# A change to a kernel

A Trainium2 kernel in Tile. Each change is traced through the code before it is run; then its result is given, and at the end why.

## The inputs

From the reference program:

~~~python
D_MODEL = 1024
BATCH = 1
SEQ = 256
DEPTH = 2
EPS = 1e-6
A_HEADS = 8
A_DHEAD = 64
A_QK = A_HEADS * 2 * A_DHEAD
A_V = A_HEADS * 2 * A_DHEAD
Q_BLOCK = 128
M_HEADS = 8
M_DQK = 64
M_DV = 128
M_QK = M_HEADS * M_DQK
M_V = M_HEADS * M_DV
CONV_K = 4
CHUNK = 64
F_BIAS_OFFSET = 3.0
D_FF = 2816
FFN_SCALE = 0.5
SPLIT_SIZES = [A_QK, A_QK, A_V, M_QK, M_QK, M_V, M_V, M_HEADS, M_HEADS, 2 * D_MODEL]
SPLIT_IDX = [int(v) for v in np.cumsum(SPLIT_SIZES)[:-1]]
C_IN = int(sum(SPLIT_SIZES))
kernel_name = "hybrid_diffattn_mlstm_macaron"
_drawn_inputs = setup_inputs
def setup_inputs(seed: int = 0) -> dict:
    key = jax.random.key(seed)
    ks = iter(jax.random.split(key, 32))
    L = DEPTH
    def nrm(shape, scale):
        return scale * jax.random.normal(next(ks), shape, jnp.float32)
    def gain(shape):
        return 1.0 + nrm(shape, 0.05)
    return {
        "x": nrm((BATCH, SEQ, D_MODEL), 1.0),
        "ffn1_norm_pre": gain((L, D_MODEL)),
        "ffn1_w_gu": nrm((L, D_MODEL, 2 * D_FF), D_MODEL ** -0.5),
        "ffn1_w_down": nrm((L, D_FF, D_MODEL), D_FF ** -0.5),
        "ffn1_norm_post": gain((L, D_MODEL)),
        "mix_norm_pre": gain((L, D_MODEL)),
        "w_in": nrm((L, D_MODEL, C_IN), D_MODEL ** -0.5),
        "attn_lam_q1": nrm((L, A_DHEAD), 0.1),
        "attn_lam_k1": nrm((L, A_DHEAD), 0.1),
        "attn_lam_q2": nrm((L, A_DHEAD), 0.1),
        "attn_lam_k2": nrm((L, A_DHEAD), 0.1),
        "attn_norm_w": gain((L, 2 * A_DHEAD)),
        "conv_w": nrm((L, CONV_K, 2 * M_QK), CONV_K ** -0.5),
        "conv_b": nrm((L, 2 * M_QK), 0.02),
        "igate_b": nrm((L, M_HEADS), 0.1),
        "fgate_b": F_BIAS_OFFSET + nrm((L, M_HEADS), 0.5),
        "mlstm_norm_w": gain((L, M_HEADS, M_DV)),
        "w_proj_a": nrm((L, A_V, D_MODEL), A_V ** -0.5),
        "w_proj_m": nrm((L, M_V, D_MODEL), M_V ** -0.5),
        "gate_b": nrm((L, 2 * D_MODEL), 0.01),
        "w_out": nrm((L, D_MODEL, D_MODEL), D_MODEL ** -0.5),
        "mix_norm_post": gain((L, D_MODEL)),
        "ffn2_norm_pre": gain((L, D_MODEL)),
        "ffn2_w_gu": nrm((L, D_MODEL, 2 * D_FF), D_MODEL ** -0.5),
        "ffn2_w_down": nrm((L, D_FF, D_MODEL), D_FF ** -0.5),
        "ffn2_norm_post": gain((L, D_MODEL)),
    }
def setup_inputs(seed=0):
    import zlib
    import numpy as np
    out = dict(_drawn_inputs(seed))
    spreads = {}
    factors = {'attn_lam_q2': 3.45, 'conv_b': 3.218, 'igate_b': 64.0, 'gate_b': 8.0}
    for name, (base, spread) in spreads.items():
        noise = np.random.default_rng([zlib.crc32(name.encode()), seed]).standard_normal(out[name].shape)
        drawn = base * np.exp(spread * noise) if base else spread * noise
        out[name] = __import__('jax').numpy.asarray(drawn.astype(out[name].dtype))
    for name, factor in factors.items():
        out[name] = (out[name] * factor).astype(out[name].dtype)
    return out
~~~

## The kernel

This version passes the check below. Parts that the changes do not touch are left out, as marked.

~~~python
import heapq
import math
from contextlib import ExitStack
import concourse.bass as bass
import concourse.tile as tile
from concourse import mybir
from concourse.masks import make_identity
from concourse._compat import with_exitstack
F32 = mybir.dt.float32
F32R = mybir.dt.float32r
BF16 = mybir.dt.bfloat16
AF = mybir.ActivationFunctionType
ALU = mybir.AluOpType
AX = mybir.AxisListType
P = 128
D = 1024
KD = D // P
T = 2
FF = 2816
FC = 256
NCH = FF // FC
H = 8
EPS = 1e-6
NEG = -1e30
RAW_BUFS = 5
W_BUFS = 8
MM_NS = 216
TR_NS = 107
WARM0 = 5
WARM1 = 4
AHEAD = 4
# ... lines 32 to 38 stand in the diff
WAIT_XT1 = 2700
WAIT_XT2 = 0
WAIT_MT = 2500
WAIT_HIDDEN = 3200
WAIT_TURN = 5500
WAIT_GATE0 = 2500
WAIT_GATE1 = 9000
WAIT_GATE2 = 7000
WAIT_PROB0 = 3700
WAIT_PROB = 4500
WAIT_PROBT = 2500
WAIT_YA = 4000
WAIT_CONV = 1500
WAIT_NUM = 3200
WAIT_YM = 3800
ATT_AT0 = 0
ATT_AT1 = 600
ATT_STEP0 = 7200
ATT_STEP1 = 7200
REC_AT0 = 1500
REC_AT1 = 500
REC_STEP0 = 7000
REC_STEP1 = 7000
COLS = 49
class WeightStream:
    def __init__(self, nc, raw, hi, lo):
        self.nc, self.raw_pool, self.hi, self.lo = nc, raw, hi, lo
        self.items, self.index, self.left, self.raws, self.done = [], {}, [], {}, {}
        self.loads, self.needs, self.paces = [], [], []
        self.loaded = self.split = self.retired = self.free = 0
        self.last = 0
        self.free = RAW_BUFS
    def _load(self, src, dims, pool=None):
        self.loads.append((src, dims, pool))
        return len(self.loads) - 1
    def _item(self, key, dims, uses, before, after=None, pace=PACE):
        if key is not None:
            self.index[key] = len(self.items)
        self.items.append((dims, before, after))
# ... lines 78 to 124 stand in the diff
        return flat.rearrange(f"p ({' '.join(names)}) -> p {' '.join(names)}", **dict(zip(names, dims)))
    def load_to(self, n):
        while self.loaded < min(n, len(self.loads)):
            i = self.loaded
            src, dims, pool = self.loads[i]
            if pool is None:
# ... lines 131 to 138 stand in the diff
            self.loaded += 1
    def split_parts(self, parts):
        nc = self.nc
        i = self.split
        dims, before, after = self.items[i]
        m = math.prod(dims)
        self.load_to(self.needs[i])
        raw = before()
        if raw is not None:
            hi = self.hi.tile([P, D], F32R, tag="whi", name=f"whi{i}")
            lo = self.lo.tile([P, D], F32R, tag="wlo", name=f"wlo{i}")
            for at in range(0, m, m // parts):
                c = slice(at, at + m // parts)
                nc.scalar.copy(hi[:, c], raw[:, c])
# ... lines 153 to 158 stand in the diff
        self.split += 1
        self.load_to(self.needs[i] + LOADS_AHEAD)
    def split_to(self, n):
        while self.split < min(n, len(self.items)):
            for _ in self.split_parts(1):
                pass
    def tick(self, now):
        while self.retired < self.split and self.left[self.retired] <= 0:
            self.retired += 1
        if self.split < min(self.retired + W_BUFS, len(self.items)) and now >= self.last + self.paces[self.split]:
            self.split_to(self.split + 1)
            self.last = now
    def get(self, key, used):
        i = self.index[key]
        self.split_to(i + 1)
        self.left[i] -= used
        return self.done[i]
class Flow:
    def __init__(self, weights):
        self.now, self.heap, self.count, self.weights = 0, [], 0, weights
    def spawn(self, gen, wait=0):
        task = [False]
        self._push(wait, gen, task)
        return task
    def _push(self, wait, gen, task):
        heapq.heappush(self.heap, (self.now + wait, self.count, gen, task))
        self.count += 1
    def step(self):
        ready, _, gen, task = heapq.heappop(self.heap)
        self.now = max(self.now, ready)
        try:
            cost, wait = next(gen)
        except StopIteration:
            task[0] = True
            return
        self.now += cost
        self._push(wait, gen, task)
    def ran(self, n):
        self.now += MM_NS * n
        while self.heap and self.heap[0][0] <= self.now:
            self.step()
        self.weights.tick(self.now)
    def need(self, *tasks):
        while not all(t[0] for t in tasks):
            self.step()
@with_exitstack
def kernel_body(ctx: ExitStack, tc: tile.TileContext, I, out):
    nc = tc.nc
    x_in = I["x"]
    L = I["w_in"].shape[0]
    ctx.enter_context(tc.manual_schedule(engines={mybir.EngineType.PE}))
    const = ctx.enter_context(tc.tile_pool(name="const", bufs=1))
    big = ctx.enter_context(tc.tile_pool(name="big", bufs=13))
    xtp = ctx.enter_context(tc.tile_pool(name="xtp", bufs=1))
    raw_pool = ctx.enter_context(tc.tile_pool(name="raw", bufs=RAW_BUFS))
    hi_pool = ctx.enter_context(tc.tile_pool(name="whi", bufs=W_BUFS))
    lo_pool = ctx.enter_context(tc.tile_pool(name="wlo", bufs=W_BUFS))
    w4 = ctx.enter_context(tc.tile_pool(name="w4", bufs=4))
    wb = ctx.enter_context(tc.tile_pool(name="wb", bufs=2))
    w2 = ctx.enter_context(tc.tile_pool(name="w2", bufs=4))
    w1 = ctx.enter_context(tc.tile_pool(name="w1", bufs=6))
    sm = ctx.enter_context(tc.tile_pool(name="sm", bufs=3))
    acc = ctx.enter_context(tc.tile_pool(name="acc", bufs=4, space=bass.MemoryType.PSUM))
    mm = ctx.enter_context(tc.tile_pool(name="mm", bufs=2, space=bass.MemoryType.PSUM))
    tr = ctx.enter_context(tc.tile_pool(name="tr", bufs=2, space=bass.MemoryType.PSUM))
# ... lines 224 to 251 stand in the diff
    GLM, GLA = [("gl", 2), ("gl", 3)], [("gl", 0), ("gl", 1)]
    SHAPES = {"va": (4, 256), "vg": (3, 272)}
    def add_chunk(l, c):
        w = I["w_in"][l].rearrange("(k p) c -> p k c", p=P)
        nk, n = SHAPES.get(c[0], (2, 512))
        for k in range(0, KD, nk):
            kk = min(nk, KD - k)
            ks = slice(k, k + kk)
            if c[0] == "vg":
                src = [(w[:, ks, 2304:2560], (slice(None), slice(0, 256))),
                       (w[:, ks, 6144:6160], (slice(None), slice(256, 272)))]
            else:
                at = 2048 if c[0] == "va" else C0[c[0]] + 512 * c[1]
                src = [(w[:, ks, at:at + n], ())]
            W.add((l, "in", c, k // nk), src, (kk, n))
    def add_proj(l, n):
        for k in range(KD):
            W.add((l, n, k), [(I[n][l, k * P:(k + 1) * P, :], ())], (D,))
    for l in range(L):
        add_ffn(l, 1)
        for c in CHUNKS + GLM:
            add_chunk(l, c)
        add_proj(l, "w_proj_a")
        for c in GLA:
            add_chunk(l, c)
        add_proj(l, "w_proj_m")
        add_proj(l, "w_out")
        add_ffn(l, 2)
    x = const.tile([P, T, D], F32, name="x")
    first_row = const.tile([KD, P], F32, name="first_row")
    def x_half(t, hh):
        s = slice(512 * hh, 512 * hh + 512)
        nc.sync.dma_start(out=x[:, t, s], in_=x_in[0, t * P:(t + 1) * P, s])
    nc.scalar.dma_start(out=first_row, in_=I["ffn1_norm_pre"][0].rearrange("(k p) -> k p", p=P))
    x_half(0, 0)
    idle = w1.tile([P, 384], F32, tag="w1", name="idle")
    nc.vector.memset(idle, 0.0)
    W.load_to(2)
    x_half(1, 0)
    x_half(0, 1)
    W.load_to(3)
    x_half(1, 1)
    W.load_to(5)
    ident = const.tile([P, P], F32, name="ident")
    make_identity(nc, ident)
    nhalf = const.tile([P, 16], F32, name="nhalf")
    nc.gpsimd.memset(nhalf, -0.5)
    qmask = const.tile([P, P], F32, name="qmask")
    nc.gpsimd.memset(qmask, 0.0)
    nc.gpsimd.affine_select(out=qmask, in_=qmask, compare_op=ALU.is_ge, fill=NEG, base=0,
                            pattern=[[-1, P]], channel_multiplier=1)
    smask = const.tile([P, P], F32, name="smask")
    nc.gpsimd.memset(smask, 0.0)
    nc.gpsimd.affine_select(out=smask, in_=smask, compare_op=ALU.is_ge, fill=NEG, base=0,
                            pattern=[[1, P]], channel_multiplier=-1)
    econst = const.tile([P, 16], F32, name="econst")
    nc.gpsimd.memset(econst, math.e)
    ones_h = const.tile([H, 256], F32, name="ones_h")
    nc.gpsimd.memset(ones_h, 1.0)
    sel = const.tile([32 + H, H], F32R, name="sel")
    cols = const.tile([P, L * COLS], F32, name="cols")
    lamn = const.tile([P, L], F32, name="lamn")
    gbias = const.tile([P, L, 2 * H], F32, name="gbias")
    def small_operands():
        nc.vector.tensor_tensor(sel, ident[0:32 + H, 0:H], ident[0:32 + H, 32:32 + H], op=ALU.add)
        rows = w1.tile([L * COLS, P], F32, tag="w1", name="rows")
        lamv = [w1.tile([P, 4, 64], F32, tag="w1", name=f"lamv{l}") for l in range(L)]
        for l in range(L):
# ... lines 320 to 326 left out
            for j, n in enumerate(("attn_lam_q1", "attn_lam_k1", "attn_lam_q2", "attn_lam_k2")):
# ... lines 328 to 330 left out
        nc.tensor.transpose(out=pc[:, :L * COLS], in_=rows, identity=ident[:L * COLS, :L * COLS])
        nc.vector.tensor_copy(cols, pc[:, :L * COLS])
        for l in range(L):
# ... lines 334 to 344 left out
            nc.vector.scalar_tensor_tensor(lamn[:, l:l + 1], ex[:, 1:2], -lam_init, ex[:, 0:1],
                                           op0=ALU.add, op1=ALU.subtract)
        yield 107, 0
    def row(ap, nm, after):
        b = wb.tile([P, D], F32, tag="wb", name=nm)
        nc.gpsimd.tensor_copy(b[:, 0:1], after)
        nc.sync.dma_start(out=b, in_=ap.partition_broadcast(P))
        return b
    def split_out(dst_h, dst_l, src, ns):
        nc.scalar.copy(dst_h, src)
        yield 0, 250 + ns
        nc.vector.tensor_tensor(dst_l, src, dst_h.bitcast(F32), op=ALU.subtract)
    def columns_split_out(dst_h, dst_l, src, w, nm):
        s = w2.tile([P, 4, P], F32, tag="w2", name=nm)
        nc.vector.tensor_tensor(s, src, w.unsqueeze(2).broadcast_to([P, 4, P]), op=ALU.mult)
        yield 0, 800
        yield from split_out(dst_h, dst_l, s, 480)
    def scaled_split_out(dst_h, dst_l, src, w):
        nc.scalar.activation(dst_h, src, AF.Copy, scale=w)
        yield 0, 800
        nc.vector.scalar_tensor_tensor(dst_l, src, w, dst_h.bitcast(F32), op0=ALU.mult, op1=ALU.subtract)
    def new_xT(t, nm):
        return tuple(xtp.tile([P, KD, P], F32R, tag=f"xT{p}{t}", name=f"{nm}{p}{t}") for p in "hl")
    def transposes(src, g, nm):
        pt = tr.tile([P, 4, P], F32, tag="tr", name=f"{nm}p{g}")
        for j in range(4):
            k = 4 * g + j
            nc.tensor.transpose(out=pt[:, j, :], in_=src[:, k * P:(k + 1) * P], identity=ident)
        return pt
    def transposed(src, xT, nm):
        pts = []
        for g in range(2):
            pts.append(transposes(src, g, nm))
            yield 4 * TR_NS, 200 + WAIT_XT2
            nc.scalar.copy(xT[0][:, 4 * g:4 * g + 4, :], pts[g])
        for g in range(2):
            yield 0, 400
            hi = xT[0][:, 4 * g:4 * g + 4, :]
            nc.vector.tensor_tensor(xT[1][:, 4 * g:4 * g + 4, :], pts[g], hi.bitcast(F32), op=ALU.subtract)
    def squares(src, scale, nm, halves):
        ss = sm.tile([P, 2], F32, tag="ss", name=f"{nm}_ss")
        for hh in halves:
            junk = w2.tile([P, 512], BF16, tag="junk", name=f"{nm}_j{hh}", bufs=2)
            nc.scalar.activation(junk, src[:, 512 * hh:512 * hh + 512], AF.Square, scale=scale,
                                 accum_out=ss[:, hh:hh + 1])
        return ss
    def rsqrt(dst, ss, eps, nm):
        v = sm.tile([P, 1], F32, tag="rv", name=f"{nm}_v")
        nc.gpsimd.tensor_scalar(v, ss[:, 0:1], ss[:, 1:2], eps, op0=ALU.add, op1=ALU.add)
# ... lines 394 to 397 left out
    class Sublayer:
# ... lines 399 to 403 left out
        def begin(self):
            self.post = self.pre = None
            if self.pre_row is not None:
                self.rt = sm.tile([P, T], F32, tag="rt", name=f"{self.nm}rt", bufs=2)
                self.xT, self.tasks, self.rests = [None] * T, [None] * T, [[True]] * T
        def load(self, after):
            self.post = row(self.post_row, f"{self.nm}post", after)
            if self.pre_row is not None:
                self.pre = row(self.pre_row, f"{self.nm}pre", after)
        def prepare(self, t):
            self.yw = w4.tile([P, D], F32, tag="w4", name=f"{self.nm}yw{t}")
# ... lines 415 to 420 left out
        def finish(self, t):
# ... lines 422 to 425 left out
            def update(s):
                nc.vector.scalar_tensor_tensor(x[:, t, s], yw[:, s], r, x[:, t, s], op0=ALU.mult, op1=ALU.add)
            if self.pre is None:
# ... lines 429 to 432 left out
            xw = w4.tile([P, D], F32, tag="w4", name=f"{self.nm}xw{t}")
            xT = new_xT(t, f"{self.nm}xT")
            def task():
                yield 0, WAIT_RMS
                for s in hs:
                    update(s)
                    nc.vector.tensor_tensor(xw[:, s], x[:, t, s], self.pre[:, s], op=ALU.mult)
                yield 0, WAIT_XT1 if t else WAIT_XT
                if t == 1:
                    W.tick(W.last + PACE)
                yield from transposed(xw, xT, f"{self.nm}xT{t}")
                inverse_rms(t, self.rt, f"{self.nm}n{t}")
            self.xT[t] = xT
            self.tasks[t] = self.rests[t] = flow.spawn(task())
            W.last = flow.now + HOLD
    def mm3(ps, s, w, first, last):
        sh, sl = s
        wh, wl = w
        nc.tensor.matmul(ps, lhsT=sh, rhs=wh, start=first, stop=False)
        flow.ran(1)
        nc.tensor.matmul(ps, lhsT=sh, rhs=wl, start=False, stop=False)
        flow.ran(1)
        nc.tensor.matmul(ps, lhsT=sl, rhs=wh, start=False, stop=last)
        flow.ran(1)
    def new_y(nm):
        return [acc.tile([P, 512], F32, tag="acc", name=f"{nm}_{hh}") for hh in range(2)]
    def dense(y, s, w, first, last, halves=(0, 1)):
        for hh in halves:
            c = slice(512 * hh, 512 * hh + 512)
            mm3(y[hh], s, (w[0][:, c], w[1][:, c]), first, last)
    def dense_tail(ys, n, ks, operand, weights, prepare, half, finish):
        for t in range(T):
            prepare(t)
            for hh in range(2):
                for k in ks:
                    dense(ys[t], operand(t, k), weights(k, 512), k == 0, k == n - 1, (hh,))
                half(t, ys[t][hh], hh)
            finish(t)
    def turns(c, ahead):
        all_k, head, rest = range(KD), range(ahead), range(ahead, KD)
        if c == 0:
            return [(0, 0, all_k), (0, 1, head), (1, 0, all_k)] if ahead else [(0, 0, all_k), (1, 0, all_k)]
        return [(0, 0, rest if c == 1 else all_k), (1, 0, all_k)]
    def new_ps(nm, ks):
        pool, tag = (mm, "mm") if len(ks) == KD else (acc, "acc")
        return pool.tile([P, 512], F32, tag=tag, name=nm)
    def ffn(l, n, sub_in, so):
        hT = {}
        tasks = {}
        def hidden(c, t, ps, rt):
            sg = w1.tile([P, FC], F32, tag="w1", name=f"sg{l}{n}_{c}_{t}")
            nc.scalar.activation(sg, ps[:, 0:FC], AF.Silu, scale=rt)
            yield 0, 600
            hh = w1.tile([P, FC], F32, tag="w1", name=f"hh{l}{n}_{c}_{t}")
            nc.vector.scalar_tensor_tensor(hh, ps[:, FC:], rt, sg, op0=ALU.mult, op1=ALU.mult)
            yield 0, WAIT_HIDDEN
            pt = tr.tile([P, 2, P], F32, tag="tr", name=f"hp{l}{n}_{c}_{t}")
            for j in range(2):
                nc.tensor.transpose(out=pt[:, j, :], in_=hh[:, j * P:(j + 1) * P], identity=ident)
            yield 2 * TR_NS, 200
            yield from split_out(hT[c][0][:, t], hT[c][1][:, t], pt, 264)
        pss = {}
        S = {}
        def new_hT(c):
# ... lines 497 to 515 stand in the diff
                yield 0, 1500
        def two_chunks(c):
            flow.need(summed)
            key = (l, n, "gu", c)
            x = {f"a{t + 1}{i + 1}": [[sub_in.xT[t][p][:, 2 * k + i, :] for k in range(4)] for p in range(2)]
                 for t in range(T) for i in range(2)}
            for name in S:
                x[name] = [[S[name][:, p, k, :] for k in range(4)] for p in range(2)]
            def product(a, b):
                ps = mm.tile([P, 512], F32, tag="mm", name=f"{a}{l}{n}_{c}")
                for k in range(4):
                    m, h = divmod(k, 2)
                    w = [z[:, h, :] for z in W.get((key, b, m), 512)]
                    mm3(ps, (x[a][0][k], x[a][1][k]), w, k == 0, k == 3)
                return ps
            def room(nm):
                return w2.tile([P, 512], F32, tag="w2", name=f"{nm}{l}{n}_{c}")
            def ready(cc, t, ps):
                if cc not in hT:
                    new_hT(cc)
                tasks[cc, t] = flow.spawn(hidden(cc, t, ps, sub_in.rt[:, t:t + 1]))
            def add(out, ps, other):
                nc.vector.tensor_tensor(out, ps, other, op=ALU.add)
            c11, u2, u3, c22 = (room(nm) for nm in ("c11", "u2", "u3", "c22"))
            nc.scalar.copy(c11, product("a11", "11"))
            add(u2, product("s2", "t2"), c11)
            add(c11, product("a12", "21"), c11)
            ready(c, 0, c11)
            add(u3, product("s3", "t3"), u2)
            p5 = product("s1", "t1")
            add(c22, p5, u3)
            ready(c + 1, 1, c22)
            add(u2, p5, u2)
            add(u3, product("a22", "t4"), u3)
            ready(c, 1, u3)
            add(u2, product("s4", "22"), u2)
            ready(c + 1, 0, u2)
        def gu(c, t, ks):
            flow.need(sub_in.tasks[t])
            xh, xl = sub_in.xT[t]
            if ks[0] == 0:
                pss[c, t] = new_ps(f"gu{l}{n}_{c}_{t}", ks)
            for k in ks:
                w = [p[:, k % 2].rearrange("p g f -> p (g f)") for p in W.get((l, n, "gu", c, k // 2), 2 * FC)]
                mm3(pss[c, t], (xh[:, k, :], xl[:, k, :]), w, k == 0, k == KD - 1)
            if ks[-1] == KD - 1:
                flow.need(sub_in.rests[t])
                if t == 0:
                    new_hT(c)
                tasks[c, t] = flow.spawn(hidden(c, t, pss.pop((c, t)), sub_in.rt[:, t:t + 1]))
        def operand(t, k):
            c, j = divmod(k, 2)
            flow.need(tasks[c, t])
# ... lines 569 to 585 stand in the diff
                        dense(ys[t], operand(t, k), weights(k, D), k == 0, False)
            if c == 0:
                ys = [new_y(f"y{l}{n}_{t}") for t in range(T)]
            if c == 3:
                so.load(hT[2][0][:, 0, 0, 0:1].bitcast(F32))
        dense_tail(ys, 2 * NCH, range(2 * NCH - 4, 2 * NCH), operand, weights, so.prepare,
                   lambda t, y, hh: so.half(t, y, hh, 1.0 / 16.0), so.finish)
    def mix(l, sub_in, so):
        cb = l * COLS
        rt = sub_in.rt
        rq = sm.tile([P, T], F32, tag="rq", name=f"rq{l}", bufs=2)
        rh = sm.tile([P, T], F32, tag="rh", name=f"rh{l}", bufs=2)
        pss = {}
        def columns(c, t, ks, handle):
            nk, n = SHAPES.get(c[0], (2, 512))
            flow.need(sub_in.tasks[t])
            xh, xl = sub_in.xT[t]
            if ks[0] == 0:
                pss[c, t] = new_ps(f"in{l}_{c[0]}{c[1]}_{t}", ks)
            for k in ks:
                w = [p[:, k % nk] for p in W.get((l, "in", c, k // nk), n)]
                mm3(pss[c, t][:, :n], (xh[:, k, :], xl[:, k, :]), w, k == 0, k == KD - 1)
            if ks[-1] == KD - 1:
                flow.need(sub_in.rests[t])
                if c == CHUNKS[0]:
                    nc.vector.tensor_scalar_mul(rq[:, t:t + 1], rt[:, t:t + 1], 0.125)
                    nc.vector.tensor_scalar_mul(rh[:, t:t + 1], rt[:, t:t + 1], 0.5)
                handle(t, pss.pop((c, t)))
        def chunk(c, handle):
            at = (CHUNKS + GLM + GLA).index(c)
            for t, i, ks in turns(at, sub_in.ahead):
                columns(CHUNKS[at + i] if i else c, t, ks, handle)
        def proj(n, sT, tasks):
            ys = [new_y(f"{n}{l}_{t}") for t in range(T)]
            def operand(t, k):
                flow.need(*tasks[t])
                return sT(t, k)
            def weights(k, used):
                return W.get((l, n, k), used)
            for t in range(T):
                for k in range(KD // 2):
                    dense(ys[t], operand(t, k), weights(k, D), k == 0, False)
            return ys, KD, range(KD // 2, KD), operand, weights
        qT, kT, v, qk, mv, hm, mo = ({} for _ in range(7))
        yaT, ymT = {}, {}
        joins = {}
        pairs = [False] * (H // 2)
        tasks = {}
        def to_T(dst, scale, g, nm):
            dst[g] = bt(f"{nm}T{l}_{g}").rearrange("p (h q) -> p h q", h=4)
            def turn(t, ps):
                s = w2.tile([P, 512], F32, tag="w2", name=f"{nm}{l}_{g}_{t}")
                nc.scalar.activation(s, ps, AF.Copy, scale=scale[:, t:t + 1])
                yield 0, WAIT_TURN
                pt = tr.tile([P, 4, P], F32, tag="tr", name=f"{nm}p{l}_{g}_{t}")
                for j in range(4):
                    nc.tensor.transpose(out=pt[:, j, :], in_=s[:, j * P:(j + 1) * P], identity=ident)
                yield 4 * TR_NS, 200
                nc.vector.tensor_copy(dst[g][:, :, t * P:(t + 1) * P], pt)
            def handle(t, ps):
                tasks[nm, g, t] = flow.spawn(turn(t, ps))
# ... lines 647 to 652 left out
        def gates():
# ... lines 654 to 657 left out
            na, e, d, s, s2, a, b, lf = (s16(n) for n in ("na", "ge", "gd", "gs", "gs2", "ga", "gb", "glf"))
# ... lines 659 to 665 left out
            nc.vector.tensor_tensor(s2, s, s, op=ALU.mult)
            nc.vector.tensor_scalar_mul(a, s2, 1.0 / 15.0)
            for n in (13, 11, 9, 7, 5, 3):
                yield 0, 300
                nc.vector.scalar_tensor_tensor(b, a, 1.0 / n, s2, op0=ALU.add, op1=ALU.mult)
                a, b = b, a
            nc.vector.scalar_tensor_tensor(b, a, 1.0, s, op0=ALU.add, op1=ALU.mult)
            nc.vector.tensor_scalar_min(na, fg, 0.0)
            nc.vector.scalar_tensor_tensor(lf, b, -2.0, na, op0=ALU.mult, op1=ALU.add)
# ... lines 675 to 684 left out
            nc.vector.tensor_tensor_scan(F, ones_h, gT[:, 256:], 0.0, op0=ALU.mult, op1=ALU.add)
            nc.vector.tensor_tensor(g, gT[:, 0:256], F, op=ALU.subtract)
            yield 0, 600
            nc.vector.tensor_tensor_scan(M, g, g, 0.0, op0=ALU.max, op1=ALU.max)
            nc.vector.tensor_tensor(m, F, M, op=ALU.add)
            for dst, src in ((slice(0, 256), slice(0, 256)), (slice(256, 384), slice(128, 256))):
                nc.vector.tensor_scalar_mul(nMh[:, dst], M[:, src], -1.0)
                nc.vector.scalar_tensor_tensor(nMl[:, dst], M[:, src], -1.0, nMh[:, dst].bitcast(F32),
                                               op0=ALU.mult, op1=ALU.subtract)
# ... lines 694 to 705 left out
        def v0(half):
            def handle(t, ps):
                dst = v[0][:, t, 2 * half:2 * half + 2, :].rearrange("p h d -> p (h d)")
                nc.scalar.activation(dst, ps[:, 0:256], AF.Copy, scale=rt[:, t:t + 1])
                if half:
                    nc.vector.scalar_tensor_tensor(gsb[:, t, :], ps[:, 256:272], rt[:, t:t + 1], gbias[:, l, :],
                                                   op0=ALU.mult, op1=ALU.add)
# ... lines 713 to 715 left out
        def group_norm(src, g, mul, eps, nm):
            sq = w4.tile([P, T, 4, P], F32, tag="w4", name=f"{nm}sq{l}_{g}")
            yield 0, 200
            nc.scalar.activation(sq, src, AF.Square)
# ... lines 720 to 722 left out
            nc.vector.tensor_scalar(ss, ss, mul, eps, op0=ALU.mult, op1=ALU.add)
# ... lines 724 to 726 left out
            nc.vector.tensor_tensor(src, src, r.rearrange("p (t h) -> p t h", t=T).unsqueeze(3).broadcast_to([P, T, 4, P]),
                                    op=ALU.mult)
        def join(key, n, then, wait):
            joins[key] = joins.get(key, 0) + 1
            if joins[key] == n:
                tasks[key] = flow.spawn(then, wait)
        def attend(h, o):
# ... lines 734 to 742 left out
            sums = sm.tile([P, T, 2], F32, tag="sums", name=f"sums{nm}")
# ... lines 744 to 747 left out
            def maxima(mp):
                dg = S[mp][:, P:3 * P].rearrange("p (b k) -> p b k", b=2)
                nc.vector.tensor_tensor(dg, dg, qmask.unsqueeze(1).broadcast_to([P, 2, P]), op=ALU.add)
                nc.vector.tensor_reduce(nmx[:, 1, mp:mp + 1], d1[mp], axis=AX.X, op=ALU.max, negate=True)
                nc.vector.tensor_reduce(nmx[:, 0, mp:mp + 1], d0[mp], axis=AX.X, op=ALU.max, negate=True)
            def exps(mp):
                nc.scalar.activation(p1[:, mp, :], d1[mp], AF.Exp, bias=nmx[:, 1, mp:mp + 1],
                                     accum_out=sums[:, 1, mp:mp + 1])
                nc.scalar.activation(p0[:, mp, :], d0[mp], AF.Exp, bias=nmx[:, 0, mp:mp + 1],
                                     accum_out=sums[:, 0, mp:mp + 1])
# ... lines 758 to 769 left out
            nc.vector.reciprocal(rec, sums)
            ratio = sm.tile([P, T], F32, tag="ratio", name=f"ratio{nm}")
            nc.vector.scalar_tensor_tensor(ratio, sums[:, :, 0], lamn[:, l:l + 1], rec[:, :, 1],
                                           op0=ALU.mult, op1=ALU.mult)
            a = w1.tile([P, 3, P], F32, tag="w1", name=f"a{nm}")
            nc.vector.scalar_tensor_tensor(a[:, 0, :], p0[:, 1, :], ratio[:, 0:1], p0[:, 0, :],
                                           op0=ALU.mult, op1=ALU.add)
            nc.vector.scalar_tensor_tensor(a[:, 1:3, :].rearrange("p b k -> p (b k)"), p1[:, 1, :],
                                           ratio[:, 1:2], p1[:, 0, :], op0=ALU.mult, op1=ALU.add)
# ... lines 779 to 804 left out
        def conv(c, base):
            s = w4.tile([P, T, 512], F32, tag="w4", name=f"{c[0]}{l}")
            def turn():
                for jp in range(2):
# ... lines 809 to 824 left out
                    for n in (2, 1, 0):
                        yield 0, 800
                        for j in range(2):
                            o = 3 - n
                            nc.vector.scalar_tensor_tensor(ys[j][:, o:], pt[:, j, :T * P - o], w[j][n], ys[j][:, o:],
                                                           op0=ALU.mult, op1=ALU.add)
# ... lines 831 to 835 left out
                    for j in range(2):
                        nc.vector.scalar_tensor_tensor(qk[jp][:, base // 2 + j, :], th[:, j, :], 1.0, ys[j],
                                                       op0=ALU.add, op1=ALU.mult)
            def handle(t, ps):
                nc.scalar.activation(s[:, t, :], ps, AF.Copy, scale=rt[:, t:t + 1])
                if t == 1:
                    tasks[c[0]] = flow.spawn(turn(), WAIT_CONV)
# ... lines 843 to 850 left out
        def recur(i):
# ... lines 852 to 859 left out
            for cols_out, src, dst in ((slice(0, 256), slice(0, P), slice(0, 2 * P)),
                                       (slice(256, 384), slice(P, 2 * P), slice(P, 2 * P))):
                for j in range(2):
                    r = slice(64 * j, 64 * j + 64)
                    nc.tensor.matmul(Ss[j][:, cols_out], lhsT=qk[g][r, 2 + i % 2, src], rhs=qk[g][r, i % 2, dst],
                                     start=True, stop=True)
            yield 1100, 200
            for j in range(2):
                A, h = As[j], 2 * i + j
                dg = A.rearrange("p (a b) -> p a b", a=2)[:, :, 0:P]
                nc.vector.tensor_tensor(dg, dg, smask.unsqueeze(1).broadcast_to([P, 2, P]), op=ALU.add)
# ... lines 871 to 877 left out
                flow.spawn(recurred(h, ps), WAIT_NUM)
            pairs[i] = True
        def recurred(h, ps):
# ... lines 881 to 889 left out
            dn = sm.tile([P, T], F32, tag="dn", name=f"dn{nm}")
            nc.vector.tensor_tensor(dn, num[:, :, P], em[:, :, h], op=ALU.max)
            nc.vector.scalar_tensor_tensor(dn, num[:, :, P], -1.0, dn, op0=ALU.mult, op1=ALU.max)
            rc = sm.tile([P, T], F32, tag="rc", name=f"rc{nm}")
            nc.vector.reciprocal(rc, dn)
# ... lines 895 to 899 left out
        def normed(g):
            yield from group_norm(hm[g], g, 4.0 / P, 4.0 * EPS, "hn")
            join(("ym", g), 2, gated(g), 200)
        def gated(g):
            hs = hm[g].rearrange("p t h v -> p t (h v)")
            ms = mo[g].rearrange("p t h v -> p t (h v)")
            nc.vector.scalar_tensor_tensor(hs, ms, 1.0, hs, op0=ALU.add, op1=ALU.mult)
# ... lines 907 to 915 left out
        def to_mo(g):
            mo[g] = bt(f"mo{l}_{g}").rearrange("p (t h v) -> p t h v", t=T, h=4)
            def handle(t, ps):
                nc.scalar.activation(mo[g][:, t].rearrange("p h d -> p (h d)"), ps, AF.Tanh, scale=rh[:, t:t + 1])
                if t == 1:
                    join(("ym", g), 2, gated(g), 1000)
            return handle
        def spread(first, heads, start, step):
            for i, h in enumerate(heads):
                flow.spawn(first(h), start + step * i)
        def need_joined(key):
            while key not in tasks:
                flow.step()
            flow.need(tasks[key])
        chunk(("q", 0), to_T(qT, rq, 0, "q"))
        so.load(rt[:, 0:1])
# ... lines 932 to 935 left out
        tasks["gates"] = flow.spawn(gates(), WAIT_GATE0)
        o0 = w4.tile([P, T, 4, P], F32, tag="w4", name=f"o{l}_0")
# ... lines 938 to 943 left out
        o1 = w4.tile([P, T, 4, P], F32, tag="w4", name=f"o{l}_1")
# ... lines 945 to 948 left out
        flow.need(tasks["gates"], tasks["mq"], tasks["mk"])
# ... lines 950 to 966 left out
        def to_gate(i):
            s = slice(512 * (i % 2), 512 * (i % 2) + 512)
            def gate(t, ps):
                z = w2.tile([P, 512], F32, tag="w2", name=f"gz{l}_{i}_{t}")
                nc.vector.scalar_tensor_tensor(z, ps, rt[:, t:t + 1], gb[i], op0=ALU.mult, op1=ALU.add)
                yield 0, 1000
                if i < 2:
                    nc.scalar.activation(z, z, AF.Tanh, scale=0.5)
                    yield 0, 800
                    nc.vector.scalar_tensor_tensor(ma[t][:, s], z, 1.0, ma[t][:, s], op0=ALU.add, op1=ALU.mult)
# ... lines 977 to 980 left out
            def handle(t, ps):
                tasks["gate", i, t] = flow.spawn(gate(t, ps))
# ... lines 983 to 994 left out
        flow.need(tasks["gate", 1, 0])
        mT, merged, u = [None] * T, [[None], [None]], {}
        def u_tile(t):
            u[t] = w4.tile([P, D], F32, tag="w4", name=f"mu{l}_{t}")
        def merge(t, y, hh):
            s = slice(512 * hh, 512 * hh + 512)
            nc.vector.scalar_tensor_tensor(u[t][:, s], gm[t][:, s], 1.0, y, op0=ALU.add, op1=ALU.mult)
            nc.vector.tensor_tensor(u[t][:, s], u[t][:, s], ma[t][:, s], op=ALU.add)
        def merge_done(t):
            mT[t] = new_xT(t, f"mT{l}")
            merged[t][0] = flow.spawn(transposed(u[t], mT[t], f"mT{l}_{t}"), WAIT_MT)
# ... lines 1006 to 1011 left out
    order = [(l, n) for l in range(L) for n in range(3)]
    subs = []
    for i, (l, n) in enumerate(order):
        after = order[i + 1] if i + 1 < len(order) else None
        subs.append(Sublayer(i, I[norms[n][1]][l], I[norms[after[1]][0]][after[0]] if after else None))
    sub = Sublayer(-1, None, I["ffn1_norm_pre"][0])
    sub.begin()
    first_cols = const.tile([P, KD], F32, name="first_cols")
# ... lines 1020 to 1022 left out
    def first_split(t, g, n=2):
# ... lines 1024 to 1030 left out
        for m, ks in ms:
            yield from split_out(sub.xT[t][0][:, ks, :], sub.xT[t][1][:, ks, :], m, 0)
            yield
    def first_square(t, hh):
# ... lines 1035 to 1039 left out
        if hh == 1:
            rsqrt(sub.rt[:, t:t + 1], first_ss[t], EPS, f"n0{t}")
    def run(gen):
        for _ in gen:
            pass
    def first_chunk(gu):
        W.last = 10 ** 9
        gu(0, 0, range(0, 3))
        first_T(1, 0)
        run(first_split(1, 0))
        gu(0, 0, range(3, 4))
        run(W.split_parts(1))
        first_square(0, 0)
        gu(0, 1, range(0, 2))
# ... lines 1054 to 1056 left out
        gu(0, 1, range(2, 4))
# ... lines 1058 to 1060 left out
        gu(0, 0, range(4, 6))
        run(W.split_parts(1))
        gu(0, 1, range(4, 6))
        run(W.split_parts(1))
        first_square(1, 1)
        W.last = flow.now - PACE
        gu(0, 0, range(6, 8))
        gu(0, 1, range(6, 8))
    for t in range(T):
        sub.xT[t] = new_xT(t, "x0T")
    def keep_busy(n):
        pi = tr.tile([P, 512], F32, tag="tr", name=f"idle{n}")
        for _ in range(n):
            nc.tensor.matmul(pi[:, 0:P], lhsT=idle[:, 0:P], rhs=idle[:, P:2 * P], start=True, stop=True)
    with tc.manual_schedule(engines={mybir.EngineType.Activation, mybir.EngineType.DVE}):
# ... lines 1076 to 1078 left out
        nc.tensor.transpose(out=pc[:, :KD], in_=first_row, identity=ident[:KD, :KD])
        nc.vector.tensor_copy(first_cols, pc[:, :KD])
# ... lines 1081 to 1084 left out
        w = W.split_parts(2)
        next(w)
        next(stages)
        for _ in range(3):
# ... lines 1089 to 1091 left out
        run(W.split_parts(2))
    sub.tasks = sub.rests = [[True]] * T
    sub.first_chunk = first_chunk
    flow.spawn(small_operands(), 60000)
    for i, (l, n) in enumerate(order):
        so = subs[i]
        so.begin()
        if n == 1:
            mix(l, sub, so)
        else:
            ffn(l, 1 if n == 0 else 2, sub, so)
        sub = so
# ... lines 1104 to 1126 left out
~~~

## The check

Each version is built for the chip and then run in the instruction-level simulator with its race detector on. The run must end, and the outputs must be finite and agree with the reference within bounds. A version can fail by a data race, a semaphore race, a deadlock, NaN or inf, wrong values, a read of memory that it has not written, or a refusal by the build. The simulator fills memory that was never written with NaN and refuses most reads of bytes that still belong to an earlier tile. Tile gives a tile its slot at its first write; tiles of one tag take their slots in the order in which the code first writes them, while other ready work may be reordered; a deadlock over slots is found when the kernel is built. The race detector takes semaphore waits and drains, with what follows from them, as order. Queue order serves between TensorE's matmuls and transposes, except in the row-tile case below; on another engine it does not order a compute instruction's write after an earlier compute instruction's read, whatever the distance. It also counts as data races, when nothing orders them, two engines on one PSUM bank and 32-partition quadrant, reads included; two matmuls from different row tiles of one tiling mode into one bank and quadrant; and two Pool instructions in which different Q7 cores both read or both write the same 16 partitions, the cores being counted from each operand's start partition. A wait on an engine's compute instruction covers its earlier compute instructions. Most reads of SBUF or PSUM bytes last written under another tensor's name are refused, padding included.

## Change 1, to the kernel above

~~~diff
--- before.py
+++ after.py
@@ -32,7 +32,9 @@
 PACE = 3600
 PACE_B = 1300
 LOADS_AHEAD = 8
-BLOCKS = (2, 6)
+BLOCKS0 = (6,)
+BLOCKS = (3, 7)
+PACE_A = 2300
 HOLD = 4700
 WAIT_RMS = 1600
 WAIT_XT = 1700
@@ -78,47 +80,46 @@
         self.left.append(uses * math.prod(dims) if key is not None else 0)
         self.needs.append(len(self.loads))
         self.paces.append(pace)
-    def add(self, key, src, dims):
+    def add(self, key, src, dims, pace=PACE):
         i = self._load(src, dims)
         def before():
             self.free += 1
             return self.raws.pop(i)
-        self._item(key, dims, T, before)
+        self._item(key, dims, T, before, None, pace)
     def add_blocks(self, key, b, pools):
         nc = self.nc
         dims = (2, 512)
         L, R = {}, self.raws
-        sub = lambda o, x, y: nc.vector.tensor_tensor(R[o], R[x], R[y], op=ALU.subtract)
         def load(*names):
             for n in names:
                 L[n] = self._load(b[n], dims, pools.get(n[0]))
-        def keep(n):
-            return lambda: R[L[n]]
-        load(("11", 0), ("11", 1))
+        def sub(o, x, y, m):
+            def do():
+                if (o, m) not in L:
+                    L[o, m] = (key, o, m)
+                    pool, tag = pools[o]
+                    R[L[o, m]] = pool.tile([P, D], F32, tag=tag, name=f"{o}{m}")
+                nc.vector.tensor_tensor(R[L[o, m]], R[L[x, m]], R[L[y, m]], op=ALU.subtract)
+            return do
         for m in range(2):
-            self._item((key, "11", m), dims, 1, keep(("11", m)), None, PACE_B)
-        for m in range(2):
-            load(("12", m), ("22", m))
-            def prep(m=m):
-                sub(L["11", m], L["12", m], L["11", m])
-                L["t2", m] = (key, m)
-                pool, tag = pools["t2"]
-                R[L["t2", m]] = pool.tile([P, D], F32, tag=tag, name=f"t2{m}")
-                sub(L["t2", m], L["22", m], L["11", m])
-                sub(L["12", m], L["22", m], L["12", m])
-            self._item(None, dims, 0, prep, None, PACE_B)
-        for m in range(2):
-            self._item((key, "t2", m), dims, 1, keep(("t2", m)), None, PACE_B)
-        load(("21", 0), ("21", 1))
-        for m in range(2):
-            def done(m=m):
-                sub(L["t2", m], L["21", m], L["t2", m])
-                R.pop(L["21", m])
-                self.free += 1
-            self._item((key, "21", m), dims, 1, keep(("21", m)), done, PACE_B)
-        for n, r in (("t3", "12"), ("t1", "11"), ("t4", "t2"), ("22", "22")):
-            for m in range(2):
-                self._item((key, n, m), dims, 1, keep((r, m)), lambda r=r, m=m: R.pop(L[r, m]), PACE_B)
+            load(("12", m), ("22", m), ("11", m))
+            for o, x, y in (("t3", "22", "12"), ("12", "12", "11"), ("t2", "22", "12")):
+                self._item(None, dims, 0, sub(o, x, y, m), None, PACE_B)
+        def rest():
+            for n, r in (("11", "11"), ("t2", "t2"), ("21", "21"), ("t3", "t3"), ("t1", "12"), ("t4", "t2"), ("22", "22")):
+                for m in range(2):
+                    if n == "21":
+                        load(("21", m))
+                    def before(r=r, m=m):
+                        return R[L[r, m]]
+                    def after(n=n, r=r, m=m):
+                        if n == "21":
+                            sub("t2", "21", "t2", m)()
+                            self.free += 1
+                        if n != "t2":
+                            R.pop(L[r, m])
+                    self._item((key, n, m), dims, 1, before, after, PACE_B)
+        return rest
     def _view(self, tile, dims):
         names = "abc"[: len(dims)]
         flat = tile[:, :math.prod(dims)]
@@ -131,8 +132,11 @@
                 if self.free == 0:
                     return
                 self.free -= 1
+            gated = pool is not None
             pool, tag = pool or (self.raw_pool, "raw")
             self.raws[i] = pool.tile([P, D], F32, tag=tag, name=f"raw{i}")
+            if gated:
+                self.nc.gpsimd.tensor_copy(self.raws[i][:, 0:1], self.gate)
             dst = self._view(self.raws[i], dims)
             for s, part in src:
                 self.nc.sync.dma_start(out=dst[(slice(None),) + part], in_=s)
@@ -153,6 +157,7 @@
                 yield
                 nc.vector.tensor_tensor(lo[:, c], raw[:, c], hi[:, c].bitcast(F32), op=ALU.subtract)
                 yield
+            self.gate = hi[:, 0:1].bitcast(F32)
             self.done[i] = (self._view(hi, dims), self._view(lo, dims))
         if after is not None:
             after()
@@ -224,28 +229,31 @@
     def bt(nm, dt=F32, n=D):
         return big.tile([P, n], dt, tag="big", name=nm)
     W = WeightStream(nc, raw_pool, hi_pool, lo_pool)
-    block_pools = {"11": (big, "big"), "22": (big, "big"), "12": (w4, "w4"), "t2": (w4, "w4")}
+    block_pools = {"11": (big, "big"), "22": (big, "big"), "12": (big, "big"), "t2": (w4, "w4"), "t3": (w4, "w4")}
     flow = Flow(W)
     def add_ffn(l, n):
         gu, dn = I[f"ffn{n}_w_gu"][l], I[f"ffn{n}_w_down"][l]
         guv = gu.rearrange("(k p) (g f) -> p k g f", p=P, g=2)
+        at = BLOCKS0 if (l, n) == (0, 1) else BLOCKS
+        rest = None
         for c in range(NCH):
-            if c in BLOCKS:
+            if c + 1 in at:
                 blocks = {}
                 for i in range(2):
                     for j in range(2):
                         for m in range(2):
                             blocks[f"{i + 1}{j + 1}", m] = [
-                                (guv[:, 4 * m + 2 * h + i, :, (c + j) * FC:(c + j + 1) * FC],
-                                 (h,)) for h in range(2)]
-                W.add_blocks((l, n, "gu", c), blocks, block_pools)
-            elif c - 1 not in BLOCKS:
+                                (guv[:, 4 * m + 2 * h + i, :, (c + 1 + j) * FC:(c + 2 + j) * FC], (h,)) for h in range(2)]
+                rest = W.add_blocks((l, n, "gu", c + 1), blocks, block_pools)
+            if c in at:
+                rest()
+            elif c - 1 not in at:
                 for kp in range(KD // 2):
                     src = [(guv[:, 2 * kp + j, :, c * FC:(c + 1) * FC], (j,)) for j in range(2)]
-                    W.add((l, n, "gu", c, kp), src, (2, 2, FC))
+                    W.add((l, n, "gu", c, kp), src, (2, 2, FC), PACE_A if c + 1 in at else PACE)
             for k in range(2 * c - 2, 2 * c if c < NCH - 1 else 2 * NCH):
                 if k >= 0:
-                    W.add((l, n, "dn", k), [(dn[k * P:(k + 1) * P, :], ())], (D,))
+                    W.add((l, n, "dn", k), [(dn[k * P:(k + 1) * P, :], ())], (D,), PACE_A if c + 1 in at else PACE)
     C0 = dict(q=0, k=1024, v=2048, mq=3072, mk=3584, mv=4096, mo=5120, gate=6144, gl=6160)
     CHUNKS = [("q", 0), ("k", 0), ("va", 0), ("vg", 0), ("q", 1), ("k", 1), ("v", 1), ("mq", 0), ("mk", 0),
               ("mv", 0), ("mv", 1), ("mo", 0), ("mo", 1)]
@@ -497,19 +505,24 @@
             pair = big.tile([P, 2, T, 2, P], F32R, tag="big", name=f"hT{l}{n}_{c}")
             hT[c] = [pair[:, p] for p in range(2)]
         def sums():
-            (h0, l0), (h1, l1) = sub_in.xT
-            f = [w4.tile([P, KD, P], F32, tag="w4", name=f"xf{l}{n}_{t}") for t in range(T)]
-            for t, (h, lo) in enumerate(sub_in.xT):
-                nc.vector.tensor_tensor(f[t], h.bitcast(F32), lo.bitcast(F32), op=ALU.add)
-                yield 0, 2500
-            a = {(t, i): f[t].rearrange("p (k i) q -> p i k q", i=2)[:, i] for t in range(T) for i in range(2)}
             raw = {}
-            for name, x0, y0, op in (("s1", a[1, 0], a[1, 1], ALU.add), ("s2", "s1", a[0, 0], ALU.subtract),
-                                     ("s3", a[0, 0], a[1, 0], ALU.subtract), ("s4", a[0, 1], "s2", ALU.subtract)):
+            def part(name, t, i):
+                h, lo = (z.bitcast(F32).rearrange("p (k i) q -> p i k q", i=2)[:, i] for z in sub_in.xT[t])
                 raw[name] = w2.tile([P, 4, P], F32, tag="w2", name=f"{name}{l}{n}")
-                nc.vector.tensor_tensor(raw[name], raw.get(x0, x0) if isinstance(x0, str) else x0,
-                                        raw[y0] if isinstance(y0, str) else y0, op=op)
-                yield 0, 1500
+                nc.vector.tensor_tensor(raw[name], h, lo, op=ALU.add)
+            part("s3", 1, 0)
+            yield 0, 1500
+            part("s1", 1, 1)
+            nc.vector.tensor_tensor(raw["s1"], raw["s3"], raw["s1"], op=ALU.add)
+            yield 0, 2500
+            part("s2", 0, 0)
+            nc.vector.tensor_tensor(raw["s3"], raw["s2"], raw["s3"], op=ALU.subtract)
+            yield 0, 2500
+            nc.vector.tensor_tensor(raw["s2"], raw["s1"], raw["s2"], op=ALU.subtract)
+            yield 0, 1500
+            part("s4", 0, 1)
+            nc.vector.tensor_tensor(raw["s4"], raw["s4"], raw["s2"], op=ALU.subtract)
+            yield 0, 2500
             for name in ("s1", "s2", "s3", "s4"):
                 S[name] = big.tile([P, 2, 4, P], F32R, tag="big", name=f"S{name}{l}{n}")
                 yield from split_out(S[name][:, 0], S[name][:, 1], raw[name], 500)
@@ -569,17 +582,18 @@
             return hT[c][0][:, t, j, :], hT[c][1][:, t, j, :]
         def weights(k, used):
             return W.get((l, n, "dn", k), used)
+        at = BLOCKS0 if (l, n) == (0, 1) else BLOCKS
         for c in range(NCH):
             if c == 0 and sub_in.first_chunk is not None:
                 with tc.manual_schedule(engines={mybir.EngineType.Activation, mybir.EngineType.DVE}):
                     sub_in.first_chunk(gu)
-            elif c in BLOCKS:
+            elif c in at:
                 two_chunks(c)
-            elif c - 1 not in BLOCKS:
+            elif c - 1 not in at:
                 for t, i, ks in turns(c, sub_in.ahead):
                     gu(c + i, t, ks)
-            if c == 0:
-                summed = flow.spawn(sums(), 6000)
+            if c == at[0] - 3:
+                summed = flow.spawn(sums(), 9000)
             if 1 <= c < NCH - 1:
                 for k in (2 * c - 2, 2 * c - 1):
                     for t in range(T):
~~~

### Trace

1. The hunks in order.
- Constants: `BLOCKS0 = (6,)`, `BLOCKS = (3, 7)`, `PACE_A`.
- `add` takes a pace. `add_blocks` loads 12, 22, 11 per m, makes six subtract items, and returns `rest()` for the fourteen product items.
- `load_to`: a Pool copy from `self.gate` into column 0 of each pooled raw tile before its DMA.
- `split_parts`: sets `self.gate` to column 0 of the `whi` tile just split.
- `block_pools`: 12 moves to `big`, t3 goes to `w4`. `add_ffn` registers blocks one chunk early.
- `sums`: the two `w4` tiles go; four `w2` tiles are updated in place.
- `ffn`: `at` is chosen per `(l, n)`; `sums` is spawned at `at[0] - 3`.

2. Arithmetic of the weights. Per m: `t3 = 22 - 12`, then `12 := 12 - 11` (t1), then `t2 = 22 - 12`, which is 22 - t1. After item 21, `t2 := 21 - t2` gives t4. The old code formed t1 = 12 - 11, t2 = 22 - t1, t3 = 22 - 12, t4 = 21 - t2. The four are identical. t3 reads 12 before it is overwritten, by item order, and Tile tracks the write after read. `rest()` orders items 11, t2, 21, t3, t1, t4, 22, as `two_chunks` consumes them; t1 reads tile 12, 11 stays pure. t2 is split before the 21 item overwrites it. This matches.

3. Pool lookup. `pools.get(n[0])` with n = ("12", m) gives `big`; 21 gives None, so it takes a raw slot, and `self.free += 1` in `after` returns it. In `sub`, (t3, m) and (t2, m) are new at first use; (12, m) is in L already. At the 21 item `L["t2", m]` exists, and `after` with n = "t2" does not pop it; t4 pops it. The 21 tile is popped after the subtract. No key is missing there.

4. Arithmetic of the sums. s3 = a21; s1 = a21 + a22; s2 = a11; s3 = a11 - a21; s2 = s1 - a11; s4 = a12 - s2. Old: s1 = a[1,0] + a[1,1], s2 = s1 - a[0,0], s3 = a[0,0] - a[1,0], s4 = a[0,1] - s2. Equal, and s3 is read for s1 before its overwrite. Both inputs start at partition 0; the view is [P, 4, P] with stride 256.

5. Chunk indices. For `at = (3, 7)`: c = 2 registers blocks for 3 and 4 (columns (c+1+j)·FC), and since 2 is not in `at` and 1 is not, also gu chunk 2. c = 3 runs `rest()`, c = 4 is skipped, c = 5 plain, c = 6 registers, c = 7 rest, c = 8 skipped, 9 and 10 plain. `ffn` skips the same chunks. `summed` is spawned at c = 0, or at c = 3 for `(6,)`, before its `flow.need`. The dn rows for k = 2c-2, 2c-1 at c = 4 need hT[3], made in `two_chunks(3)`. `so.load(hT[2]...)` at c = 3 still finds hT[2]. `turns` treats only chunks 0 and 1 specially, both plain.

6. Can `load_to` stop short of a pooled load? It returns when `free == 0` and the next load is a raw one. For the first subtract item at c = 2, `needs` counts loads up to (11, 0). All earlier raw loads belong to earlier items, already split, so they are loaded and freed; only pooled loads remain, which skip the free test. For item (21, 0): earlier raw loads are the gu and dn items of c = 2, split before `rest()` items; free is then at least enough, because look-ahead loads in order and 21 comes first. The item finds its tile.

7. Does `self.gate` exist at the first pooled load? `W.load_to(5)` at the start reaches only chunk 0 and 1 loads; in the first FFN the pooled loads lie at c = 5, after dozens of splits. Look-ahead is 8 loads from a split item. The attribute is set.

8. Is the gate a stale tile? `gate` is the latest `hi` with `raw is not None`. In `split_parts`, the first `load_to` runs before the new `hi`, so it reads the previous tile, which Tile keeps until this reader finishes; with 8 `whi` slots the reader is traced before slot reuse. Subtract items allocate no `hi`, so the gate stays the most recent tile. Column 0 was written by `nc.scalar.copy(hi[:, c], ...)` under the same name. GpSimd reads SBUF only, through a float32 bitcast; the same form stands in `row`, but legality rests on SBUF operands. Source and destination both start at partition 0, so each Q7 core keeps its 16 partitions. The DMA overwrites column 0 after the copy; Tile places the wait for that write after write, and the two DMAs cover (h = 0, 1) all 1024 columns.

9. Slots of `big` (13). For the second block of `(3, 7)`: the four S tiles live from c = 0 to the end of `two_chunks(7)`. Six block tiles are first written by look-ahead, eight loads before c = 6, so during chunk 5 or the dn items of c = 4, 5, in split order. That is 10. hT tiles: after `two_chunks(3)`, hT[2] is released by dn at c = 3, hT[3] at c = 4, hT[4] at c = 5. The block loads at c = 6 follow dn 6, 7 (c = 4), gu 5 (four loads), dn 8, 9. Look-ahead from item 22 m = 1 of block one covers dn 4, 5, 6, 7 and gu 5: no pooled load. Splitting dn 4 reaches dn 8, dn 5 reaches dn 9, but `free` caps raw loads at five ahead, so pooled loads start only once dn 9 is loaded, about the split of dn 7 or gu 5 item 0. Splits run at most 8 items ahead of retirement, so consumption may be at late `two_chunks(3)`, with hT[2], [3], [4] live: 4 + 6 + 3 = 13. The old block tiles are released by splits already done. hT[5] needs a slot later: hT[2] and hT[3] are freed by dn matmuls ahead of it on PE. In `two_chunks(7)`: hT[6], [7], [8] with six blocks shrinking: at most 13. The count fits exactly.

10. First block after `mix`: loads at c = 2 come near chunk 0 or 1, or earlier while mix tiles of `big` still live. A gate copy that lacks a slot waits on Pool, blocking `rsqrt` behind it only if Pool order is fixed; only PE is under `manual_schedule` there. The lines holding mix's tile lifetimes are partly left out. By the raw cap, loads start about the split of chunk 1, at most 8 items ahead, so inside `w_out` or chunk 0, when the projection operands have been consumed.

11. Slots of `w4` (4). t3 and t2 for two m take all four from c = 2 until t4 is split. `xw` is released after its transposes and `yw` after the update, both independent of later work; `prepare` comes after c = 10. With `sums` off `w4` no fifth tile waits inside. In `w2`, the four raw sums are freed by splits into S before `two_chunks` takes its four rooms; S written before or after the blocks totals within step 9.

12. Retirement. Subtract items have `left = 0` and retire in order; they count in the `W_BUFS` window without taking `whi` slots, so live `whi` tiles stay at or below 8.

13. Weighing. Values and indices are unchanged in effect, and no unwritten read or illegal operand shows. The remaining risk is a slot deadlock in `big`, at 13 of 13, or in `w4` across the mix boundary; no certain cycle was found. The riskiest new access is the Pool read of `self.gate`, closed by `self.gate = hi[:, 0:1].bitcast(F32)` following the full split. The forecast is a pass.

Verdict before the run: it passes the check (chance of passing: 66 in 100).

### Result

The version passed the check. It also gave the right result on a Trainium2 chip.

## Why change 1 passed

A near version deadlocked:

~~~text
DeadlockException: Deadlock detected!
Tile xf02_1_4832 (needed by I-4852, InstTensorTensor from kernel.py::511) is waiting for a slot of tag 'w4' of pool 'w4' (bufs=4); all of that tag's slots are held by t20_4840, t30_4806, t31_4849, xf02_0_4831.
Tile raw182_5027 (needed by I-5028, InstDMACopy from kernel.py::142) is waiting for a slot of tag 'raw' of pool 'raw' (bufs=5); all of that tag's slots are held by raw177_4888, raw178_4897, raw179_4918, raw180_4925, raw181_4950.
If the tiles on a line above must be live at the same time, raise bufs= for their tag or give some of them another tag.
  line 1132, in kernel: with _tile.TileContext(nc) as tc:
~~~

From that version to this one:

~~~diff
--- before.py
+++ after.py
@@ -506,17 +506,22 @@
             hT[c] = [pair[:, p] for p in range(2)]
         def sums():
-            (h0, l0), (h1, l1) = sub_in.xT
-            f = [w4.tile([P, KD, P], F32, tag="w4", name=f"xf{l}{n}_{t}") for t in range(T)]
-            for t, (h, lo) in enumerate(sub_in.xT):
-                nc.vector.tensor_tensor(f[t], h.bitcast(F32), lo.bitcast(F32), op=ALU.add)
-                yield 0, 2500
-            a = {(t, i): f[t].rearrange("p (k i) q -> p i k q", i=2)[:, i] for t in range(T) for i in range(2)}
             raw = {}
-            for name, x0, y0, op in (("s1", a[1, 0], a[1, 1], ALU.add), ("s2", "s1", a[0, 0], ALU.subtract),
-                                     ("s3", a[0, 0], a[1, 0], ALU.subtract), ("s4", a[0, 1], "s2", ALU.subtract)):
+            def part(name, t, i):
+                h, lo = (z.bitcast(F32).rearrange("p (k i) q -> p i k q", i=2)[:, i] for z in sub_in.xT[t])
                 raw[name] = w2.tile([P, 4, P], F32, tag="w2", name=f"{name}{l}{n}")
-                nc.vector.tensor_tensor(raw[name], raw.get(x0, x0) if isinstance(x0, str) else x0,
-                                        raw[y0] if isinstance(y0, str) else y0, op=op)
-                yield 0, 1500
+                nc.vector.tensor_tensor(raw[name], h, lo, op=ALU.add)
+            part("s3", 1, 0)
+            yield 0, 1500
+            part("s1", 1, 1)
+            nc.vector.tensor_tensor(raw["s1"], raw["s3"], raw["s1"], op=ALU.add)
+            yield 0, 2500
+            part("s2", 0, 0)
+            nc.vector.tensor_tensor(raw["s3"], raw["s2"], raw["s3"], op=ALU.subtract)
+            yield 0, 2500
+            nc.vector.tensor_tensor(raw["s2"], raw["s1"], raw["s2"], op=ALU.subtract)
+            yield 0, 1500
+            part("s4", 0, 1)
+            nc.vector.tensor_tensor(raw["s4"], raw["s4"], raw["s2"], op=ALU.subtract)
+            yield 0, 2500
             for name in ("s1", "s2", "s3", "s4"):
                 S[name] = big.tile([P, 2, 4, P], F32R, tag="big", name=f"S{name}{l}{n}")
~~~

The tightest place is tag `w4`, `bufs=4`. The change puts `t3` there in place of `12`, beside `t2`: four tiles over both m, as before. It registers them one chunk ahead of the block's own (`if c + 1 in at`). With `at = (3, 7)`, `sums` is spawned at c = 0 with a wait of 9000 and overlaps them. The line that keeps it right is `raw[name] = w2.tile([P, 4, P], F32, tag="w2", ...)` in `part`: `sums` takes no `w4` slot.

The near version kept `f = [w4.tile(...) for t in range(T)]`, two more tiles. Its message shows `t20_4840`, `t30_4806`, `t31_4849` and `xf02_0_4831` holding the slots while `xf02_1_4832` waits. `xf02_0` cannot be released, since its reader s2 needs s1, which reads `xf02_1`. The message does not give the rest of the cycle. Likely the second `t2` tile queues behind `xf02_1`, and the `whi` tiles whose splits free `t3` come after its split. The `raw182_5027` wait is likely a consequence.

The rule comes from the check and the message, not a skill page: a tile takes its slot at first write, in code order within a tag, so tiles that must live together cannot outnumber `bufs`.

The earlier passing kernel had the same `xf` lines. Its first block was also registered at c = 2, after the same ten items, but two `11` items stood ahead of the first `t2` write and `sums` was spawned with 6000, not 9000. Both `xf` tiles likely got slots before the `t2` tiles (not run separately).

The trace in hindsight. Step 11 decided it: "With `sums` off `w4` no fifth tile waits inside."

The same step holds false words: "take all four from c = 2 until t4 is split". The subtract items follow ten items (4 + 4 gu, 2 dn) and can run 8 ahead of retirement, so before c = 2; the message numbers `t30_4806` ahead of `xf02_0_4831`. Both `t3` tiles are popped at the t3 items; two `t2` tiles last until t4.

Step 10 rested on left-out lines for the lifetimes of `mix` tiles. Step 9 has the S tiles live "from c = 0", which is too early: `sums` is only spawned there, with 9000, and yields waits of 10500 in all before its first S tile. The count at c = 6 is unaffected.

The build settles both slot doubts, `big` at 4 + 6 + 3 = 13 and `w4` across the `mix` boundary. The run found no race on `self.gate`.

To carry over. When a change moves weight preparation earlier or adds tiles to a pool tag, list every tile of that tag first written in the new window, background tasks included, and compare with `bufs`. Then check whether each holder's release depends on a tile still waiting for a slot.
